# A change to a kernel

A Trainium2 kernel in raw Bass. Each change is traced through the code before it is run; then its result is given, and at the end why.

## The inputs

From the reference program:

~~~python
D_MODEL = 1024
BATCH = 1
SEQ = 1024
DEPTH = 1
HEAD_DIM = 64
N_HEADS_NSA = 8
N_KV_NSA = 2
GROUP = N_HEADS_NSA // N_KV_NSA
N_HEADS_FOX = 8
D_NSA = N_HEADS_NSA * HEAD_DIM
D_KV_NSA = N_KV_NSA * HEAD_DIM
D_FOX = N_HEADS_FOX * HEAD_DIM
CMP_BLOCK = 32
CMP_STRIDE = 16
CMP_RATIO = CMP_BLOCK // CMP_STRIDE
CMP_HIDDEN = 128
SLC_BLOCK = 64
TOP_N = 16
WINDOW = 512
NSA_Q_BLOCK = 64
Q_BLOCK = 128
ROPE_THETA = 500000.0
ROPE_DIM = HEAD_DIM // 4
D_FF = 2816
N_MOD = 9
RMS_EPS = 1e-6
NEG_INF = -1e30
FORCE_SCORE = 1e4
IN_SIZES = (D_NSA, D_KV_NSA, D_KV_NSA, D_KV_NSA, D_KV_NSA, D_KV_NSA, D_KV_NSA,
            3 * N_HEADS_NSA, D_FOX, D_FOX, D_FOX, N_HEADS_FOX, D_MODEL, D_MODEL)
D_IN = sum(IN_SIZES)
kernel_name = "macaron_nsa_fox_hybrid_adaln"
_drawn_inputs = setup_inputs
def setup_inputs(seed: int = 0) -> dict:
    key = jax.random.key(seed)
    ks = jax.random.split(key, 32)
    L, D = DEPTH, D_MODEL
    def w(k, shape, fan_in, mult=1.0):
        return jax.random.normal(k, shape, jnp.float32) * (mult * fan_in ** -0.5)
    def gain(k, shape):
        return 1.0 + 0.05 * jax.random.normal(k, shape, jnp.float32)
    return {
        'x': jax.random.normal(ks[0], (BATCH, SEQ, D), jnp.float32),
        'c': jax.random.normal(ks[1], (BATCH, D), jnp.float32),
        'positions': (jnp.arange(SEQ, dtype=jnp.int32)[None, :]
                      + jax.random.randint(ks[2], (BATCH, 1), 0, 1024, dtype=jnp.int32)),
        'w_ada': w(ks[3], (L, D, N_MOD * D), D, 0.5),
        'b_ada': 0.02 * jax.random.normal(ks[4], (L, N_MOD * D), jnp.float32),
        'g_ffn1': gain(ks[5], (L, D)),
        'w_gate1': w(ks[6], (L, D, D_FF), D),
        'w_up1': w(ks[7], (L, D, D_FF), D),
        'w_down1': w(ks[8], (L, D_FF, D), D_FF),
        'g_mix': gain(ks[9], (L, D)),
        'w_in': w(ks[10], (L, D, D_IN), D),
        'b_forget': 3.0 + 0.5 * jax.random.normal(ks[11], (L, N_HEADS_FOX), jnp.float32),
        'pe_ck': 0.5 * jax.random.normal(ks[12], (L, CMP_BLOCK, HEAD_DIM), jnp.float32),
        'w1_ck': w(ks[13], (L, CMP_BLOCK * HEAD_DIM, CMP_HIDDEN), CMP_BLOCK * HEAD_DIM),
        'w2_ck': w(ks[14], (L, CMP_HIDDEN, HEAD_DIM), CMP_HIDDEN),
        'pe_cv': 0.5 * jax.random.normal(ks[15], (L, CMP_BLOCK, HEAD_DIM), jnp.float32),
        'w1_cv': w(ks[16], (L, CMP_BLOCK * HEAD_DIM, CMP_HIDDEN), CMP_BLOCK * HEAD_DIM),
        'w2_cv': w(ks[17], (L, CMP_HIDDEN, HEAD_DIM), CMP_HIDDEN),
        'w_up_nsa': w(ks[18], (L, D_NSA, D), D_NSA),
        'w_up_fox': w(ks[19], (L, D_FOX, D), D_FOX),
        'w_o': w(ks[20], (L, D, D), D),
        'g_ffn2': gain(ks[21], (L, D)),
        'w_gate2': w(ks[22], (L, D, D_FF), D),
        'w_up2': w(ks[23], (L, D, D_FF), D),
        'w_down2': w(ks[24], (L, D_FF, D), D_FF),
        'g_final': gain(ks[25], (D,)),
    }
def setup_inputs(seed=0):
    import zlib
    import numpy as np
    out = dict(_drawn_inputs(seed))
    spreads = {}
    factors = {'b_ada': 3.886,
     'g_ffn1': 6.812,
     'g_mix': 8.0,
     'b_forget': 3.86,
     'pe_ck': 8.0,
     'w1_ck': 5.323,
     'w2_ck': 5.494,
     'g_ffn2': 7.317,
     'pe_cv': 6.234}
    for name, (base, spread) in spreads.items():
        noise = np.random.default_rng([zlib.crc32(name.encode()), seed]).standard_normal(out[name].shape)
        drawn = base * np.exp(spread * noise) if base else spread * noise
        out[name] = __import__('jax').numpy.asarray(drawn.astype(out[name].dtype))
    for name, factor in factors.items():
        out[name] = (out[name] * factor).astype(out[name].dtype)
    return out
~~~

## The kernel

This version passes the check below. Parts that the changes do not touch are left out, as marked.

~~~python
from contextlib import ExitStack
import concourse.bass as bass
from concourse import mybir
F32 = mybir.dt.float32
F32R = mybir.dt.float32r
BF16 = mybir.dt.bfloat16
I32 = mybir.dt.int32
ALU = mybir.AluOpType
ACT = mybir.ActivationFunctionType
AX = mybir.AxisListType
P = 128
D = 1024
T = 1024
NT = D // P
HALF = 512
NH = T // HALF
# ... lines 17 to 19 left out
N_MOD = 9
# ... lines 21 to 28 left out
SH1, SC1, GA1, SH2, SC2, GA2, SH3, SC3, GA3 = range(N_MOD)
def halves(h):
    return slice(h * HALF, (h + 1) * HALF)
# ... lines 32 to 63 left out
    bank, freed, owner, at = [], [], [None] * 4, 0
    for p, (u, r, k) in enumerate(A_PACKS):
        n = 1 if k * A_LEN[u][r] <= 4 else 2
        at = 0 if at + n > 4 else at
        before = [o for o in owner[at:at + n] if o is not None]
# ... lines 69 to 71 left out
        at = (at + n) % 4
    return bank, freed
def a_places():
    at, freed, live, seg, pos = [], [], [], 0, 0
    for s in range(A_ROWS):
        cols = a_len(s) * P
# ... lines 78 to 87 left out
A_PLACE, A_PLACE_FREED = a_places()
# ... lines 89 to 111 left out
GATE, UP = 0, 1
PAIRS = NF // 2
UNIT = (1, 7, 6, 2, 5, 4, 3)
PLAIN = [(0, b, 10 * r + k) for k in (1, 2) for r in (1, 2) for b in (GATE, UP)]
PRODUCTS = PLAIN + [(p, b, q) for p in range(1, PAIRS) for b in (GATE, UP) for q in UNIT]
AT = {e: g for g, e in enumerate(PRODUCTS)}
N_PROD = len(PRODUCTS)
SLOTS = [g if g < len(PLAIN) else UNIT.index(e[2]) for g, e in enumerate(PRODUCTS)]
BEFORE = [max((j for j in range(g) if SLOTS[j] == SLOTS[g]), default=None) for g in range(N_PROD)]
AHEAD = 6
PRELUDE = len(PLAIN)
# ... lines 123 to 126 left out
    at, step = {}, PRELUDE
# ... lines 128 to 146 left out
D_SUM_AT = [sum(D_SUM_OPS.get(j, 0) for j, _, _ in D_GROUPS[:g + 1]) for g in range(D_N)]
D_E = (16, 17, 26, 27, 0, 1, 2, 3, 4, 5, 6)
D_QUAD = {1: 1, 2: 3, 3: 2}
D_SUM = (7, 5, 6, 4)
# ... lines 151 to 157 stand in the diff
W_SUMS = {}
for p in range(1, PAIRS):
    for b in (GATE, UP):
        for n, early in ((3, 7), (1, 7), (2, 2 if p == 1 else 5), (4, 2)):
            if (p, b, n) not in FIRST_SUMS:
# ... lines 163 to 173 stand in the diff
def x_at_count(j):
# ... lines 175 to 200 left out
    name, at = {"M": ("ga", GA_AT), "V": ("tr", TR_AT) if j == 1 else ("ga", GA_AT), "F": ("lo", HI_OF), "R": ("rw", RW_AT)}[kind]
# ... lines 202 to 218 left out
O_SQ = [0, 1, 2, 3, 8, 9, 10, 11, 4, 5, 6, 7, 13, 15, 12, 14]
# ... lines 220 to 239 left out
def build(nc, aps, outs):
    ctx = ExitStack()
    with ctx:
        def sb(name, shape, dt=F32):
            return ctx.enter_context(nc.sbuf_tensor(name, shape, dt))
        def sem(name):
            return ctx.enter_context(nc.semaphore(name))
        KW = T
        ps = ctx.enter_context(nc.psum_tensor("ps", [P, 8, HALF], F32))
        ps_gate = ps[:, 0:2, :].rearrange("p a b -> p (a b)")
        ps_up = ps[:, 2:4, :].rearrange("p a b -> p (a b)")
        def ps_at(bank):
            return ps[:, bank, :]
# ... lines 253 to 260 left out
        f_r = nc.alloc_sbuf_tensor_at("f_r", [P, 28 * KW], F32, offset=r_at)
        def rt(at, n=1):
            tile, at = (r_main, at) if at < 28 else (r_z, at - 28)
            return tile[:, at * KW:(at + n) * KW]
        def ft(at, n=1):
            tile, at = (f_main, at) if at < 14 else (f_z, at - 14)
            return tile[:, at * KW:(at + n) * KW]
# ... lines 268 to 275 left out
        prod_hi_t = [rt(a)[:, 0:HALF] for a in slot_at]
        prod_lo_t = [rt(a)[:, HALF:T] for a in slot_at]
        pair_raw = [ft(8 + 2 * b, 2).rearrange("p (r c) -> p r c", r=2) for b in range(2)]
        quad_a = [{(i, j): pair_raw[b][:, i, halves(j)] for i in range(2) for j in range(2)} for b in range(2)]
        s3 = sb("s3", [P, HALF])
# ... lines 281 to 292 stand in the diff
        down_a = [(rt(a), rt(a + 1)) for a in (20, 24, 10)]
        down_a_raw = [ft(8), ft(9), ft(10)]
# ... lines 295 to 313 left out
        rstd_of = [ft(13), ft(16), ft(13), ft(11)]
        gains = sb("gains_sb", [P, 4, NT])
        b_ada = sb("b_ada_sb", [P, N_MOD, NT])
        mods = sb("mods", [P, N_MOD, NT])
        mods_half = sb("mods_half", [P, N_MOD, NT])
# ... lines 319 to 331 stand in the diff
        plain_raw = [ft(11), ft(11), ft(11)]
# ... lines 333 to 362 left out
        zero = sb("zero", [P, 1])
        ident_f = sb("ident_f", [P, P])
        gate_t = sb("gate_t", [P, NT, 24])
        rope_k = sb("rope_consts", [P, 2])
        pe2 = sb("pe2", [P, 2, 16])
        b_fg = sb("b_fg", [P, 1])
        w2_f = sb("w2_f", [P, 2, P])
# ... lines 370 to 403 left out
        part = ft(15)
        def scratch(name, shape, dt=F32):
            return nc.dram_tensor(name, shape, dt, kind="Internal").ap()
# ... lines 407 to 412 left out
        x_d = scratch("x_d", (NT, P, T))
        o_heads = [o_d[k].rearrange("n (e d) t -> (n e) d t", e=2) for k in range(2)]
        s_small = sem("small_in")
# ... lines 416 to 423 stand in the diff
        s_raw = sem("raw_out_up")
# ... lines 425 to 431 stand in the diff
            two = {n: [sem(f"f_{n}{k}") for k in range(2)] for n in ("row0", "raw")}
            return {**one, **two, "dg": [sem(f"f_dg{k}") for k in range(3)], "st": [sem(f"f_st{q}") for q in range(4)]}
        both = ffn_sems()
        fsem = [both, both]
# ... lines 436 to 445 left out
        fbase = [{**{n: f * (c + mix_counts.get(n, 0)) for n, c in once.items()}, "dg": [f * c for c in dg_once],
# ... lines 447 to 460 left out
        q_ = {n: sem(f"q_{n}") for n in
              ("const", "w", "rope", "pos", "sin", "own", "blk", "bh", "bl", "w2", "cmp",
               "gsg", "gtr", "gt", "frow", "fz", "fl", "cf", "cfd", "fe")}
# ... lines 464 to 485 left out
                e.wait_ge(osem["mm"], O_TILE_BEFORE[g] + 1)
# ... lines 487 to 511 left out
                e.wait_ge(nsem["sp"], SUM_P[k] + 4 * h + (0, 0, 1, 2, 0, 3)[n] + 1)
        a_of = {1: (0, 0), 2: (0, 1), 4: (1, 1), 5: (1, 0), 6: (0, 0), 3: (0, 1)}
        def source_of(g):
            p, b, q = PRODUCTS[g]
            if p == 0:
                return quad_a[b][q // 10 - 1, q % 10 - 1]
            return s3[:] if q == 7 else quad_a[b][a_of[q]]
# ... lines 519 to 536 left out
        def pair_loaded(e, f, p, b, row=1):
            s, z = fsem[f], fbase[f]
            if p == 0:
                e.wait_ge(s["row0"][b], z["row0"] + 16)
            if p > 0 or row == 1:
                e.wait_ge(s["raw"][b], z["raw"] + 16 * (p + 1))
        block = ctx.enter_context(nc.Block())
        w_pair = [(aps["wg1"], aps["wu1"]), (aps["wg2"], aps["wu2"])]
        w_even, w_odd = [aps["we1"], aps["we2"]], [aps["wo1"], aps["wo2"]]
        @block.sync
        def _(sp):
# ... lines 548 to 561 stand in the diff
                sp.dma_start(act_d[{1: 0, 3: 1, 2: 2}[q], p], act_q[q]).then_inc(s["st"][q], 16)
            def sum_stores(f, p):
                s, z = fsem[f], fbase[f]
# ... lines 565 to 583 left out
            def gate_up_loads(f, k):
# ... lines 585 to 630 left out
                if f == 0:
                    sp.dma_start(part_f.bitcast(I32), aps["pos"].partition_broadcast(P)).then_inc(q_["pos"], 16)
                sum_stores(f, last)
                down_load(f, 5)
# ... lines 635 to 641 stand in the diff
                        sp.wait_ge(s["st"][0], z["st"][0] + 64 * PAIRS)
                    sp.dma_start(x[:, n, :], aps["xT"][n] if f == 0 else x_d[n]).then_inc(s["xin"], 16)
                    if n in (3, 5):
                        down_load(f, 6 + n // 5)
                for g in range(8, D_N):
# ... lines 647 to 656 left out
                    if f == 0 and g == 39:
                        sp.wait_ge(both["wl"], mb["wl"] + 4)
                        sp.dma_start(plain_raw[VC_T], aps["wmix"][VC_T]).then_inc(m_["raw1"], 16)
# ... lines 660 to 662 left out
            def output(m):
# ... lines 664 to 678 stand in the diff
                sp.dma_start(pair_raw[u % 2], aps["wmix"][7 + 2 * u:9 + 2 * u].rearrange("r p c -> p r c")).then_inc(both["raw"][u % 2], 16)
# ... lines 680 to 861 left out
                output(m)
# ... lines 863 to 869 stand in the diff
            def exp_table():
                act.activation(warm[:], eps[:], ACT.Exp)
# ... lines 872 to 875 left out
                act.activation(sq_f[j % 3], x[:, X_POS[j % NT], halves(j // NT)], ACT.Square).then_inc(nsem["sq"], 1)
# ... lines 877 to 881 left out
                act.activation(sq_f[at % 3], x[:, j % NT, halves(j // NT)], ACT.Square).then_inc(nsem["sq"], 1)
            def std(k, h):
                s = nsem
                act.wait_ge(s["mm"], 2 * k + h + 1)
                act.activation(rstd_of[k][:, halves(h)], stat_of[k][h], ACT.Sqrt, bias=eps[:, 0:1],
                               scale=1.0 / D).then_inc(s["std"], 1)
# ... lines 888 to 895 stand in the diff
                               scale=nrm_a[:, k, n:n + 1]).then_inc(s["f"], 1)
            def x_high(k, q, i):
                s = nsem
                if q in (1, 2, 8, 3):
                    act.wait_ge(s["f"], 16 * k + 4 * X_ORDER.index(q) + i + 1)
                else:
                    if i == 0 and q in (4, 5):
                        act.wait_ge(both["mm"], mb["mm"] + M_PLAIN if k == 1 else fbase[k // 2]["mm"] + (4 if q == 4 else 8))
                    act.wait_ge(s["t"], x_sum_at(k, {7: 3, 6: 2, 5: 1, 4: 4}[q], i))
                act.copy(x_hi[k][q][:, i], chunk(q, i)).then_inc(s["hh"], 1)
            def weight_high(f, g):
                s, z = fsem[f], fbase[f]
                p, b, q = PRODUCTS[g]
                pair_loaded(act, f, p, b, 1 if q in (21, 22) else 0)
                if BEFORE[g] is not None:
                    act.wait_ge(s["mm"], z["mm"] + BEFORE[g] + 1)
                if p > 0 and q in (3, 5, 6, 7):
                    act.wait_ge(s["ws"], z["ws"] + W_SUM_AT[p, b, {7: 3, 5: 1, 6: 2, 3: 4}[q]])
                act.copy(prod_hi_t[SLOTS[g]], source_of(g)).then_inc(s["wh"], 1)
            def taken(f, g):
                s, z = fsem[f], fbase[f]
# ... lines 917 to 962 left out
            def plain_taken(f, i):
# ... lines 964 to 967 left out
                else:
# ... lines 969 to 975 stand in the diff
                plain_taken(f, 0)
# ... lines 977 to 998 left out
            def gate_up(f):
                for g in range(PRELUDE, N_PROD):
                    if g > PRELUDE + 2 and not late(g - 1):
                        taken(f, g - 1)
# ... lines 1003 to 1013 stand in the diff
                        for t in {2: (0,), 4: (1,), 3: (2,)}.get(q, ()):
# ... lines 1015 to 1316 left out
            def o_upper(og):
# ... lines 1318 to 1320 left out
                total, other, _ = o_part(og)
                act.copy(total, other).then_inc(asem["oa"], 1)
            def o_high(og):
                act.wait_ge(asem["oo"], og + 1)
# ... lines 1325 to 1348 stand in the diff
                plain_high(VC_T)
            down(0, 1, early_mix, mix_high)
            std(1, 1)
# ... lines 1352 to 1406 left out
            act.wait_ge(osem["mm"], O_LATE)
# ... lines 1408 to 1428 left out
        def _(pool):
# ... lines 1430 to 1445 left out
                pool.tensor_tensor(sum_p[h], sq_f[(j - 1) % 3] if n == 1 else sum_p[h], sq_f[j % 3], ALU.add).then_inc(s["sp"], 1)
# ... lines 1447 to 1452 left out
                pool.tensor_tensor(sum_p[0], sq_f[O_SQ.index(0) % 3] if j == 1 else sum_p[0], square, ALU.add).then_inc(s["sp"], 1)
# ... lines 1454 to 1469 left out
            def weight_low(f, g):
                s, z, slot = fsem[f], fbase[f], SLOTS[g]
                pool.wait_ge(s["wh"], z["wh"] + g + 1)
                pool.tensor_tensor(prod_lo_t[slot], source_of(g), prod_hi_t[slot].bitcast(F32), ALU.subtract).then_inc(s["wl"], 1)
# ... lines 1474 to 1487 left out
            def plain_low(e):
                for k in range(2):
                    pool.wait_ge(both["wh"], mb["wh"] + 2 * e + k + 1)
                    a = rt(plain_at[e][k])
                    pool.tensor_tensor(a[:, HALF:T], plain_raw[e][:, halves(k)], a[:, 0:HALF].bitcast(F32), ALU.subtract).then_inc(both["wl"], 1)
            def mix_weight_low(g):
                s = both
                pool.wait_ge(s["wh"], mb["wh"] + M_PLAIN + g + 1)
# ... lines 1496 to 1503 stand in the diff
                weight_low(0, g)
# ... lines 1505 to 1548 left out
                pool.tensor_tensor(o_w_lo[g], o_quad(*O_ORDER[g]), o_w_hi[g].bitcast(F32), ALU.subtract).then_inc(s["wl"], 1)
# ... lines 1550 to 1612 left out
        def _(dve):
# ... lines 1614 to 1635 left out
            def reciprocal(k, h):
                s = nsem
                r = rstd_of[k][:, halves(h)]
                dve.wait_ge(s["std"], 2 * k + h + 1)
                dve.reciprocal(r, r).then_inc(s["rstd"], 1)
            def shift_scale(k):
                sc = 3 * k + SC1
                dve.wait_ge(s_mods, MOD_AT[sc, 0])
                dve.scalar_tensor_tensor(nrm_a[:, k, :], mods[:, sc, :], 1.0, gains[:, k, :], ALU.add,
                                         ALU.mult).then_inc(nsem["ab"], 1)
            def x_low(k, q, i):
                s = nsem
                dve.wait_ge(s["hh"], HH[k] + x_count(q, i))
                dve.tensor_tensor(x_lo[k][q][:, i], chunk(q, i), x_hi[k][q][:, i].bitcast(F32), ALU.subtract).then_inc(s["hl"], 1)
# ... lines 1650 to 1692 left out
            def taken(f, g):
# ... lines 1694 to 1703 left out
                elif q == 5:
                    dve.tensor_tensor(p7, bank_b[b], p7, ALU.add).then_inc(s["c22"], 1)
                    if b == UP:
                        dve.wait_ge(s["c22"], z["c22"] + u + 1)
                        dve.wait_ge(s["sil"], z["sil"] + 4 * p + 2)
                        dve.tensor_tensor(act_q[3], act_q[3], p7, ALU.mult).then_inc(s["act"], 1)
                else:
                    i, n, bank = {2: (0, 1, bank_a), 4: (2, 3, bank_e), 3: (1, 4, bank_b)}[q]
                    dve.wait_ge(s["sil"], z["sil"] + 4 * p + n)
# ... lines 1713 to 1744 stand in the diff
            def plain_taken(f, i):
                s, z = fsem[f], fbase[f]
# ... lines 1747 to 1749 left out
                else:
                    dve.wait_ge(s["mm"], z["mm"] + AT[0, UP, (12, 22)[i - 2]] + 1)
                dve.wait_ge(s["sil"], z["sil"] + i + 1)
# ... lines 1753 to 1759 stand in the diff
                    t1_t3(k, i)
                weight_sum(f, 1, GATE, 3)
                weight_sum(f, 1, GATE, 1)
# ... lines 1763 to 1783 left out
            def gate_up(f):
                for g in range(PRELUDE, N_PROD):
                    if g > PRELUDE and g - 1 != AT[1, GATE, 6]:
# ... lines 1787 to 1793 stand in the diff
                        ada(p, 4 * b + UNIT.index(q))
                    if b == GATE:
                        for i in ({4: (0, 1), 3: (2, 3)} if p == 1 else {5: (0, 1), 3: (2, 3)}).get(q, ()):
# ... lines 1797 to 1812 left out
            def down_sums(f, g):
                s, z, (j, k, n), slot = fsem[f], fbase[f], D_GROUPS[g], g % 3
                e, raw, at = down_e(k, n), split2(down_w_raw[slot], n), z["ws"] + 8 * (PAIRS - 1) + D_SUM_AT[g]
# ... lines 1816 to 1830 left out
            def add_x(f, i, m, gate):
# ... lines 1832 to 1838 left out
                dve.scalar_tensor_tensor(xs, ps_at(D_BANKS[j][m]), gate[:, n:n + 1], xs, ALU.mult, ALU.add).then_inc(s["x"], 1)
            def rope_tables():
                steps = [0]
                def own(ins):
# ... lines 1843 to 1849 stand in the diff
                yield
# ... lines 1851 to 1868 left out
            def down(f, k, gate):
# ... lines 1870 to 1872 left out
                for g in range(3, D_N):
# ... lines 1874 to 1896 left out
                    if k == 1 and 36 <= g < 40:
                        for m in (2 * (g - 36), 2 * (g - 36) + 1):
                            x_low(1, (1, 2)[m // 4], m % 4)
                for m in range(4):
                    add_x(f, 6, m, gate)
# ... lines 1902 to 1926 stand in the diff
                dve.wait_ge(q_[name], n)
# ... lines 1928 to 2117 left out
                        dve.tensor_tensor(w2_lo[:], w2_f[:], w2_hi[:].bitcast(F32), ALU.subtract).then_inc(q_["w2"], 1)
# ... lines 2119 to 2248 left out
                dve.wait_ge(osem["mm"], O_AT[u, 5] + 1)
# ... lines 2250 to 2305 left out
            dve.wait_ge(nsem["rstd"], 2 * 3 + 2)
# ... lines 2307 to 2310 left out
        def _(pe):
            def stat(k, h):
# ... lines 2313 to 2315 left out
                pe.matmul(stat_of[k][h], ones_f[:], sum_p[h], start=True, stop=False)
                pe.matmul(stat_of[k][h], ones_f[:], sum_d, start=False, stop=True).then_inc(s["mm"], 1)
            def product3(out, w, wl, m, ml, start, stop):
# ... lines 2319 to 2359 stand in the diff
                pe.matmul(out, wh, lo, start=False, stop=False, skip_group_check=True)
                return pe.matmul(out, wl, hi, start=False, stop=stop, skip_group_check=True)
            def bank_ready(f, g):
                s, z = fsem[f], fbase[f]
# ... lines 2364 to 2369 left out
                elif q in (1, 7):
                    pe.wait_ge(s[("sil", "act")[b]], z[("sil", "act")[b]] + (4 * (p - 1) + (1 if q == 1 else 3)))
                if q in (2, 6):
                    pe.wait_ge(s["seed"], z["seed"] + u + 1)
                if q in (5, 4):
# ... lines 2375 to 2380 stand in the diff
                    if k == 2:
                        if h == 0:
                            pe.wait_ge(o_x[0], NT)
                            pe.wait_ge(o_x[1], o_added(4, 1))
# ... lines 2385 to 2393 stand in the diff
                                    g = AT[0, b, 10 * (r + 1) + part + 1]
# ... lines 2395 to 2401 left out
                            if k == 2 and (h, part, i) == (0, 0, 1):
                                stat(2, 1)
# ... lines 2404 to 2421 stand in the diff
                    down_ready(f, g)
# ... lines 2423 to 2432 left out
            def down_bank(f, norm, j, m):
                s, z = fsem[f], fbase[f]
# ... lines 2435 to 2441 stand in the diff
                    pe.wait_ge(s["x"], z["x"] + {6: 0, 5: 4, 4: 8, 3: 12, 2: 16}[j] + m + 1)
                    if j == 2 and m == 3:
                        pe.wait_ge(nsem["std"], 2 * norm + 1)
            def down_units(f, norm, units):
                for g, k, m in units:
# ... lines 2447 to 2451 left out
                    wh, wl = (t[:, c + m * P:c + (m + 1) * P] for t in (w_hi, w_lo))
# ... lines 2453 to 2470 left out
                pe.wait_ge(nsem["std"], 4)
# ... lines 2472 to 2728 left out
def layout(inputs):
    import numpy as np
    A = {k: np.asarray(v) for k, v in inputs.items()}
    cols = lambda w: np.ascontiguousarray(w.reshape(NT, P, -1, P).transpose(2, 1, 0, 3)).reshape(-1, P, D)
    out = {
        "xT": np.ascontiguousarray(A["x"][0].T).reshape(NT, P, T),
# ... lines 2735 to 2742 stand in the diff
    q_n, k_c, v_c, k_s, v_s, k_w, v_w, g_n, q_f, k_f, v_f, f_l, g_a, g_b = (w[:, at[i]:at[i + 1]] for i in range(14))
    gate_cols = np.zeros((D, P), w.dtype)
# ... lines 2745 to 2769 left out
def kernel(**inputs):
# ... lines 2771 to 2775 left out
    aps = {k[3:]: nc.dram_tensor(k, a.shape, mybir.dt.from_np(a.dtype), kind="ExternalInput").ap() for k, a in arrays.items()}
# ... lines 2777 to 2780 left out
~~~

## The check

Each version is built for the chip and then run in the instruction-level simulator with its race detector on. The run must end, and the outputs must be finite and agree with the reference within bounds. A version can fail by a data race, a semaphore race, a deadlock, NaN or inf, wrong values, a read of memory that it has not written, or a refusal by the build. The simulator fills memory that was never written with NaN and refuses most reads of bytes that still belong to an earlier tile.

## Change 1, to the kernel above

~~~diff
--- before.py
+++ after.py
@@ -151,7 +151,7 @@
 X_DONE = 4 * len(D_EVACS)
 X_POS = (4, 5, 6, 7, 0, 1, 2, 3)
 HL, HH = (0, 32, 64), (0, 32, 64)
-SQ = (0, NT, 3 * NT, 5 * NT)
+SQ = (0, 2 * NT, 4 * NT, 6 * NT)
 X_ORDER = (1, 2, 8, 3, 7, 6, 5, 4)
 X_SUMS = [(n, i) for i in range(4) for n in (1, 3)] + [(2, i) for i in range(4)] + [(4, i) for i in range(4)]
 FIRST_SUMS = [(1, GATE, n) for n in (3, 1, 2, 4)] + [(1, UP, n) for n in (3, 1)]
@@ -163,11 +163,14 @@
                 W_SUMS.setdefault(AT[p, b, 1] - early, []).append((p, b, n))
 W_SUM_ORDER = FIRST_SUMS + [e for g in sorted(W_SUMS) for e in W_SUMS[g]]
 W_SUM_AT = {e: k + 1 for k, e in enumerate(W_SUM_ORDER)}
-MOD_ORDER = (SC1, SH1, *range(2, N_MOD))
-MOD_STEPS = [(j, part) for j in MOD_ORDER for part in ((0, 1) if j in (GA1, GA3) else (0,))]
-MOD_AT = {e: k + 1 for k, e in enumerate(MOD_STEPS)}
-ADA_DVE = {SC1: (0, 2, 4, 5, 6, 7), SH1: (0, 2, 3, 4, 5, 6, 7)}
-ADA0 = len(ADA_DVE[SC1]) + len(ADA_DVE[SH1])
+MOD_STEPS = [(j, part) for j in range(2, N_MOD) for part in ((0, 1) if j in (GA1, GA3) else (0,))]
+MOD_AT = {e: NT + k + 1 for k, e in enumerate(MOD_STEPS)}
+MODS = NT + len(MOD_STEPS)
+ADA0 = NT
+ADA_ALL = ADA0 + NT * (N_MOD - 2)
+ADA_TILE = (20, 22, 24, 26, 4, 6, 12, 14)
+START = [("c", 0), ("r", 0)] + [("s", n) for n in range(NT)] + [("r", 1), ("c", 1)]
+START_AT = {e: k + 1 for k, e in enumerate(START)}
 def e_loaded(f, i):
     r = 2 + i
     return (16 * (1 + 2 * (N_MOD - 2)) if r < 4 else 16) + 16 * (f + 1)
@@ -281,12 +284,9 @@
         act_q = [ft(12 + q // 2)[:, halves(q % 2)] for q in range(4)]
         p7_up, p7_gate = ft(5)[:, 0:HALF], ft(5)[:, HALF:T]
         bank_a, bank_b, bank_e = [ps_at(0), ps_at(3)], [ps_at(1), ps_at(4)], [ps_at(2), ps_at(5)]
-        ada_first = f_r[:, 0:24 * KW].rearrange("p (q t) -> p q t", q=24)
-        ada_acc = [ps_gate, ps_up]
-        x_sq = [f_r[:, (8 + n) * KW:(9 + n) * KW] for n in range(NT)]
-        ada_sum = [f_r[:, (24 + j) * KW:(25 + j) * KW] for j in range(2)]
+        ada_first = [f_r[:, a * KW:(a + 2) * KW].rearrange("p (s t) -> p s t", s=2) for a in ADA_TILE]
+        x_sq = [f_r[:, 10 * KW + k * HALF:10 * KW + (k + 1) * HALF] for k in range(4)]
         ada_raw = [ft(r) for r in range(4)]
-        ada_sb = ft(4)
         def split2(tile, n=2):
             return tile[:, 0:n * HALF].rearrange("p (k c) -> p k c", k=n)
         down_w = [(rt(a), rt(a + 1)) for a in (18, 22, 8)]
@@ -319,13 +319,15 @@
         c_raw = sb("c_raw", [P, NT])
         c_act = sb("c_act", [P, NT])
         nrm_a = sb("nrm_a", [P, 3, NT])
+        b_one = sb("b_one", [P, NT])
+        rs = sb("rs", [P, NT])
         warm = sb("warm", [P, 1])
         ones_f = sb("ones_f", [P, P])
         ones_r = sb("ones_r", [P, P], F32R)
         eps = sb("eps", [P, 1])
-        ps_mod0, ps_mod1 = ps[:, 4, 0:NT], ps[:, 5, 0:NT]
+        ps_sq, ps_r = ps[:, 4, 0:NT], ps_at(5)
+        ps_sh = ps[:, 5, 0:NT]
         ps_stat = ps[:, 6:8, :].rearrange("p a b -> p (a b)")
-        ps_mod = ps[:, 2, 0:NT]
         stat_of = [[ps_at(1 if k in (1, 3) and h == 0 else 6 + h) for h in range(NH)] for k in range(4)]
         rope_s, rope_c = ft(13), ft(12)
         ang, turns, part_f = ft(15), ft(16), ft(18)
@@ -416,8 +418,8 @@
         s_x = [sem(f"x_in{n}") for n in range(NT // 2)]
         s_ada = [sem(f"ada_in{r}") for r in range(8)]
         s_ada_used = sem("ada_used")
-        s_x_sq = sem("x_squares_paired")
-        s_mod_mm = sem("mod_mm")
+        s_sq_used = sem("x_squares_used")
+        s_start = sem("first_on_pe")
         s_mods = sem("mods_done")
         s_c = sem("c_act")
         s_const = sem("const")
@@ -425,7 +427,7 @@
         s_spill = [sem(f"x_spilled{h}") for h in range(NH)]
         s_out = sem("out_done")
         nsem = {n: sem(f"n_{n}") for n in ("sq", "sp", "sd", "mm", "std", "rstd", "u", "f", "hh", "hl", "ab", "t")}
-        s_ada_sb = sem("ada_sum_in_sbuf")
+        s_root = sem("first_root_inverse")
         def ffn_sems():
             one = {n: sem(f"f_{n}") for n in ("wh", "wl", "mm", "ws", "half", "seed", "p7", "u3", "c22", "sil", "act",
                                                  "dh", "dl", "ah", "al", "dn", "x", "xin", "ts")}
@@ -548,14 +550,12 @@
             sp.dma_start(c_raw[:], aps["c"]).then_inc(s_small, 16)
             sp.dma_start(b_ada[:], aps["b_ada"]).then_inc(s_small, 16)
             sp.dma_start(gains[:], aps["gains"]).then_inc(s_small, 16)
-            for tile, name in ((rope_k, "rope_k"), (pe2, "pe2"), (b_fg, "b_fg"), (w2_f, "w2")):
-                sp.dma_start(tile[:], aps[name]).then_inc(s_small, 16)
             def pair_load(f, p, b):
                 sp.dma_start(pair_raw[b], w_pair[f][b][2 * p:2 * p + 2].rearrange("r p c -> p r c")).then_inc(fsem[f]["raw"][b], 16)
             def pair_row(f, b, row):
                 sp.dma_start(pair_raw[b][:, row], w_pair[f][b][row]).then_inc(fsem[f][("row0", "raw")[row]][b], 16)
             def ada(j, m):
-                sp.dma_start(ada_raw[m % 4], aps["w_ada"][m * P:(m + 1) * P, j * D:(j + 1) * D]).then_inc(s_ada[m % 4], 16)
+                sp.dma_start(ada_raw[m % 4], aps["ada"][NT * (j - 2) + m]).then_inc(s_ada[m % 4], 16)
             def act_store(f, p, q):
                 s, z = fsem[f], fbase[f]
                 sp.wait_ge(s["act"], z["act"] + 4 * p + ACT_ORDER[p].index(q) + 1)
@@ -635,7 +635,7 @@
             def down_loads(f, k, stores=False):
                 s, z = fsem[f], fbase[f]
                 if f == 0:
-                    sp.wait_ge(s_mod_mm, N_MOD)
+                    sp.wait_ge(s_ada_used, ADA_ALL)
                 sp.wait_ge(nsem["hl"], HL[k] + 4 * len(X_ORDER))
                 for n in range(NT):
                     if n == 6:
@@ -664,15 +664,24 @@
                 n, h, signal, count = FINAL[m]
                 sp.wait_ge((s_fin_a, s_fin_d)[signal], count)
                 sp.dma_start(outs["outT"][n, :, halves(h)], x[:, n, halves(h)]).then_inc(s_out, 16)
-            for i in range(4):
-                sp.dma_start(x[:, 2 * i:2 * i + 2, :], aps["xT"][2 * i:2 * i + 2].rearrange("n p t -> p n t")).then_inc(s_x[i], 16)
-            for j in (SC1, SH1):
-                for i in range(4):
-                    sp.dma_start(ada_first[:, 16 * j + 2 * i:16 * j + 2 * i + 2, :],
-                                 aps["w_ada"][2 * i * P:(2 * i + 2) * P, j * D:(j + 1) * D].rearrange("(r p) c -> p r c", p=P)).then_inc(s_ada[4 * j + i], 16)
+            def x_first(h):
+                for i in range(2):
+                    sp.dma_start(x[:, 4 * i:4 * i + 4, halves(h)], aps["xT"][4 * i:4 * i + 4, :, halves(h)].rearrange("n p t -> p n t")
+                                 ).then_inc(s_x[2 * h + i], 16)
+            def ada_start(n):
+                sp.dma_start(ada_first[n], aps["ada0"][n]).then_inc(s_ada[n], 16)
+            x_first(0)
+            ada_start(0)
             for row in range(2):
                 for b in (GATE, UP):
                     pair_row(0, b, row)
+            for n in range(1, 6):
+                ada_start(n)
+            x_first(1)
+            ada_start(6)
+            ada_start(7)
+            for tile, name in ((rope_k, "rope_k"), (pe2, "pe2"), (b_fg, "b_fg"), (w2_f, "w2")):
+                sp.dma_start(tile[:], aps[name]).then_inc(q_["pos"], 16)
             gate_up_loads(0, 0)
             down_loads(0, 0)
             def mix_pair(u):
@@ -863,7 +872,7 @@
             sp.wait_ge(s_out, 256)
         @block.scalar
         def _(act):
-            act.wait_ge(s_small, 112)
+            act.wait_ge(s_small, 48)
             act.activation(c_act[:], c_raw[:], ACT.Silu).then_inc(s_c, 1)
             def root_table():
                 act.activation(warm[:], eps[:], ACT.Sqrt)
@@ -888,8 +897,11 @@
             def shifted(k, m):
                 s = nsem
                 n, h = SOURCE[m]
-                if m == 0:
-                    act.wait_ge(s["ab"], k + 1)
+                if k == 0:
+                    act.wait_ge(s["ab"], n + 1)
+                    act.wait_ge(s_mods, n + 1)
+                elif m == 0:
+                    act.wait_ge(s["ab"], NT + k)
                     act.wait_ge(s_mods, MOD_AT[3 * k + SH1, 0])
                 act.wait_ge(s["u"], 16 * k + m + 1)
                 act.activation(x[:, n, halves(h)], x[:, n, halves(h)], ACT.Identity, bias=mods[:, 3 * k + SH1, n:n + 1],
@@ -969,7 +981,10 @@
                     act.wait_ge(s["mm"], z["mm"] + AT[0, GATE, (12, 22)[i - 2]] + 1)
                 act.activation(act_q[q], ps_at((0, 1, 4, 5)[i]), ACT.Silu).then_inc(s["sil"], 1)
             def first_pair(f, k):
-                for m in range(4 + k // 2, 16):
+                if k == 0:
+                    shifted(0, NT)
+                    act.wait_ge(s_ada_used, ADA0)
+                for m in range(NT if k == 0 else 5, 16):
                     if k == 2 or m + 1 < 16:
                         shifted(k, m if k == 2 else m + 1)
                     x_high(k, X_ORDER[m // 4], m % 4)
@@ -1003,11 +1018,6 @@
                     if late(g - 4):
                         taken(f, g - 4)
                     p, b, q = PRODUCTS[g]
-                    if f == 0 and 2 <= p <= 8 and (b, q) == (UP, 4):
-                        if p > 2:
-                            act.wait_ge(s_mod_mm, p)
-                        act.wait_ge(s_ada_used, ADA0 + 8 * (p - 1))
-                        act.copy(ada_sb, ps_stat).then_inc(s_ada_sb, 1)
                     for j in HI_AT.get(g, ()):
                         weight_high(f, j)
                     if p == PAIRS - 1 and b == UP:
@@ -1325,24 +1335,39 @@
                 if 2 <= og < 2 * NT:
                     act.wait_ge(s_stored[og % 2], 32 * (og // 2))
                 act.copy(o_out(og)[0], o_part(og)[0]).then_inc(asem["oh"], 1)
+            def square_first(j):
+                h, n = divmod(j, NT)
+                act.wait_ge(s_x[2 * h + n // 4], 16)
+                if j == 11:
+                    act.wait_ge(nsem["mm"], 1)
+                elif j >= 4:
+                    act.wait_ge(s_sq_used, j - 3 - (j > 11))
+                act.activation(x_sq[j % 4], x[:, n, halves(h)], ACT.Square).then_inc(nsem["sq"], 1)
+            def root_first(h):
+                act.wait_ge(nsem["mm"], h + 1)
+                act.activation(rs[:, 4 * h:4 * h + 4], ps_sq[:, 4 * h:4 * h + 4], ACT.Sqrt, bias=eps[:, 0:1],
+                               scale=1.0 / D).then_inc(nsem["std"], 1)
+            def spread_first(h):
+                act.wait_ge(s_start, START_AT["r", h])
+                act.copy(rstd_of[0][:, halves(h)], ps_r).then_inc(nsem["rstd"], 1)
             act.wait_ge(s_const, 3)
             root_table()
+            for j in range(NT):
+                square_first(j)
+            root_first(0)
+            spread_first(0)
             for n in range(NT):
-                act.wait_ge(s_x[n // 2], 16)
-                act.activation(x_sq[n], x[:, n, :], ACT.Square).then_inc(nsem["sq"], 1)
-            std(0, 0)
-            std(0, 1)
-            for g in range(2):
-                weight_high(0, g)
-            shifted(0, 0)
-            for i in range(4):
-                shifted(0, i + 1)
-                x_high(0, 1, i)
-                if i == 0:
-                    for g in range(2, 4):
+                shifted(0, n)
+                x_high(0, (1, 2)[n // 4], n % 4)
+                if n == 0:
+                    for g in range(PRELUDE):
                         weight_high(0, g)
-            for g in range(4, PRELUDE):
-                weight_high(0, g)
+                if n in (4, 5):
+                    for j in range(NT + 4 * (n - 4), NT + 4 * (n - 3)):
+                        square_first(j)
+                if n == 6:
+                    root_first(1)
+            spread_first(1)
             first_pair(0, 0)
             gate_up(0)
             def mix_high():
@@ -1496,8 +1521,9 @@
                 pool.tensor_tensor(m_lo[g % M_RING], mix_source(g), m_hi[g % M_RING].bitcast(F32), ALU.subtract).then_inc(s["wl"], 1)
             for m in range(NT):
                 scaled_x(0, m)
-            for g in range(PRELUDE):
-                weight_low(0, g)
+                if m < 4:
+                    weight_low(0, 2 * m)
+                    weight_low(0, 2 * m + 1)
             for m in range(NT, 16):
                 scaled_x(0, m)
             for g in range(PRELUDE, N_PROD):
@@ -1713,32 +1739,28 @@
                     dve.tensor_tensor(act_q[i], bank[b], act_q[i], ALU.mult).then_inc(s["act"], 1)
             def ada(p, m):
                 dve.wait_ge(s_ada[m % 4], 16 * (1 + 2 * (p - 2) + m // 4 + 1))
-                if m == 0:
-                    if p > 2:
-                        dve.wait_ge(s_ada_sb, p - 2)
-                    dve.tensor_scalar(ps_stat, ada_raw[0], c_act[:, 0:1], None, ALU.mult).then_inc(s_ada_used, 1)
-                else:
-                    dve.wait_ge(s_ada_used, ADA0 + 8 * (p - 2) + m)
-                    dve.scalar_tensor_tensor(ps_stat, ada_raw[m % 4], c_act[:, m:m + 1], ps_stat, ALU.mult, ALU.add).then_inc(s_ada_used, 1)
-            def ada_start(j, m):
-                w, ms = ada_first[:, 16 * j + m, :], ADA_DVE[j]
-                at = ms.index(m)
-                dve.wait_ge(s_ada[4 * j + m // 2], 16)
-                if at == 0:
-                    dve.tensor_scalar(ada_acc[j], w, c_act[:, m:m + 1], None, ALU.mult).then_inc(s_ada_used, 1)
-                else:
-                    dve.wait_ge(s_ada_used, at + (0 if j == SC1 else len(ADA_DVE[SC1])))
-                    out = ada_sum[j] if m == ms[-1] else ada_acc[j]
-                    dve.scalar_tensor_tensor(out, w, c_act[:, m:m + 1], ada_acc[j], ALU.mult, ALU.add).then_inc(s_ada_used, 1)
-            def squares_paired(i):
-                dve.wait_ge(nsem["sq"], 2 * i + 2)
-                dve.tensor_tensor(x_sq[2 * i], x_sq[2 * i], x_sq[2 * i + 1], ALU.add).then_inc(s_x_sq, 1)
-            def mod_start(j, out):
-                dve.wait_ge(s_mod_mm, MOD_ORDER.index(j) + 1)
-                dve.tensor_copy(mods[:, j, :], out).then_inc(s_mods, 1)
-            def mod(j, out):
-                dve.wait_ge(s_mod_mm, j + 1)
-                dve.tensor_tensor(mods[:, j, :], out, b_ada[:, j, :], ALU.add).then_inc(s_mods, 1)
+                if (p, m) == (2, 0):
+                    dve.wait_ge(s_start, START_AT["c", 1])
+                dve.scalar_tensor_tensor(ada_raw[m % 4], ada_raw[m % 4], 1.0, ps_stat, ALU.mult, ALU.mult,
+                                         accum_out=mods[:, p, m:m + 1]).then_inc(s_ada_used, 1)
+            def ada_scale(n):
+                dve.wait_ge(s_ada[n], 16)
+                if n == 0:
+                    dve.wait_ge(s_start, START_AT["c", 0])
+                w = ada_first[n][:, 0]
+                dve.scalar_tensor_tensor(w, w, 1.0, ps_stat, ALU.mult, ALU.mult, accum_out=mods[:, SC1, n:n + 1]).then_inc(s_ada_used, 1)
+                dve.wait_ge(s_ada_used, n + 1)
+                dve.scalar_tensor_tensor(nrm_a[:, 0, n:n + 1], mods[:, SC1, n:n + 1], b_one[:, n:n + 1], gains[:, 0, n:n + 1], ALU.add,
+                                         ALU.mult).then_inc(nsem["ab"], 1)
+            def ada_shift(n):
+                dve.wait_ge(s_start, START_AT["s", n])
+                dve.tensor_tensor(mods[:, SH1, n:n + 1], ps_sh[:, n:n + 1], b_ada[:, SH1, n:n + 1], ALU.add).then_inc(s_mods, 1)
+            def reciprocal_first(h):
+                dve.wait_ge(nsem["std"], h + 1)
+                dve.reciprocal(rs[:, 4 * h:4 * h + 4], rs[:, 4 * h:4 * h + 4]).then_inc(s_root, 1)
+            def mod(j):
+                dve.wait_ge(s_ada_used, ADA0 + NT * (j - 1))
+                dve.tensor_tensor(mods[:, j, :], mods[:, j, :], b_ada[:, j, :], ALU.add).then_inc(s_mods, 1)
                 if j in (GA1, GA3):
                     dve.wait_ge(s_mods, MOD_AT[j, 0])
                     dve.tensor_scalar(mods_half[:, j, :], mods[:, j, :], 0.5, None, ALU.mult).then_inc(s_mods, 1)
@@ -1753,7 +1775,7 @@
                 dve.tensor_tensor(act_q[q], ps_at((2, 3, 6, 7)[i]), act_q[q], ALU.mult).then_inc(s["act"], 1)
             def first_pair(f, k):
                 for q in (2, 8):
-                    for i in range(1 if (k, q) == (2, 2) else 0, 4):
+                    for i in range(4 if (k, q) == (0, 2) else 1 if q == 2 else 0, 4):
                         x_low(k, q, i)
                 for i in range(4):
                     x_low(k, 3, i)
@@ -1787,7 +1809,7 @@
                         taken(f, g - 1)
                     p, b, q = PRODUCTS[g]
                     if f == 0 and 3 <= p <= 9 and (b, q) == (GATE, 1):
-                        mod(p - 1, ps_mod)
+                        mod(p - 1)
                     for e in W_SUMS.get(g, ()):
                         weight_sum(f, *e)
                     if f == 0 and 2 <= p <= 8 and UNIT.index(q) < 4:
@@ -1843,7 +1865,7 @@
                     steps[0] += 1
                     ins.then_inc(q_["own"], 1)
                     dve.wait_ge(q_["own"], steps[0])
-                dve.wait_ge(q_["pos"], 16)
+                dve.wait_ge(q_["pos"], 80)
                 own(dve.tensor_copy(ang, part_f.bitcast(I32)))
                 yield
                 own(dve.tensor_scalar(ang, ang, rope_k[:, 0:1], 1.0, ALU.mult, ALU.mult))
@@ -1902,25 +1924,23 @@
                 square_sum(k, 14)
                 square_sum(k, 15)
                 reciprocal(k, 1)
-            dve.wait_ge(s_c, 1)
-            for i in range(4):
-                squares_paired(i)
-            ada_start(SC1, 0)
-            ada_start(SC1, 2)
-            reciprocal(0, 0)
-            for m in range(4, NT):
-                ada_start(SC1, m)
-            for m in ADA_DVE[SH1]:
-                ada_start(SH1, m)
-            mod_start(SC1, ps_mod0)
-            shift_scale(0)
-            mod_start(SH1, ps_mod1)
-            for i in range(4):
-                x_low(0, 1, i)
-            reciprocal(0, 1)
+            dve.wait_ge(s_small, 48)
+            dve.tensor_scalar(b_one[:], b_ada[:, SC1, :], 1.0, None, ALU.add).then_inc(s_root, 1)
+            reciprocal_first(0)
+            ada_scale(0)
+            ada_shift(0)
+            x_low(0, 1, 0)
+            for n in range(1, NT):
+                ada_scale(n)
+                ada_shift(n)
+                if n > 1:
+                    x_low(0, (1, 2)[(n - 1) // 4], (n - 1) % 4)
+                if n == 7:
+                    reciprocal_first(1)
+            x_low(0, 2, 3)
             first_pair(0, 0)
             gate_up(0)
-            dve.wait_ge(s_mods, len(MOD_STEPS))
+            dve.wait_ge(s_mods, MODS)
             down(0, 1, mods_half[:, GA1, :])
             def own(name, n, ins):
                 ins.then_inc(q_[name], 1)
@@ -2319,41 +2339,46 @@
                 pe.matmul(out, w, m, start=start, stop=False)
                 pe.matmul(out, w, ml, start=False, stop=False)
                 return pe.matmul(out, wl, m, start=False, stop=stop)
-            def mod_mm(out, total):
+            def spread_c(k):
                 for m in range(NT):
-                    mm = pe.matmul(out[:, m:m + 1], total[:, m * P:(m + 1) * P], ones_f[:, 0:1], start=True, stop=True)
-                mm.then_inc(s_mod_mm, 1)
+                    mm = pe.matmul(ps_stat[:, m * P:(m + 1) * P], c_act[:, m:m + 1].to_broadcast([P, P]), ident_f[:], start=True, stop=True)
+                mm.then_inc(s_start, 1)
+            def stat_first(j):
+                h, n = divmod(j, NT)
+                pe.wait_ge(nsem["sq"], j + 1)
+                for b in range(4):
+                    mm = pe.matmul(ps_sq[:, 4 * h + b:4 * h + b + 1], x_sq[j % 4][:, b * P:(b + 1) * P], ones_f[:, 0:1], start=False,
+                                   stop=n == NT - 1, skip_group_check=True)
+                if n == NT - 1:
+                    mm.then_inc(nsem["mm"], 1)
+                else:
+                    mm.then_inc(s_sq_used, 1)
+            def spread_root(h):
+                pe.wait_ge(s_root, h + 2)
+                if h == 1:
+                    pe.wait_ge(s_mods, NT)
+                for b in range(4):
+                    mm = pe.matmul(ps_r[:, b * P:(b + 1) * P], rs[:, 4 * h + b:4 * h + b + 1].to_broadcast([P, P]), ident_f[:], start=True, stop=True)
+                mm.then_inc(s_start, 1)
+            def ada_shift(n):
+                pe.wait_ge(s_ada[n], 16)
+                if n == 1:
+                    pe.wait_ge(nsem["rstd"], 1)
+                elif n > 1:
+                    pe.wait_ge(s_mods, n)
+                for k in range(NT):
+                    mm = pe.matmul(ps_sh[:, n:n + 1], ada_first[n][:, 1, k * P:(k + 1) * P], c_act[:, k:k + 1], start=k == 0, stop=k == NT - 1,
+                                   skip_group_check=True)
+                mm.then_inc(s_start, 1)
             pe.wait_ge(s_const, 3)
-            def stat_first(i):
-                pe.wait_ge(s_x_sq, i + 1)
-                for h in range(NH):
-                    mm = pe.matmul(stat_of[0][h], ones_f[:], x_sq[2 * i][:, halves(h)], start=i == 0, stop=i == 3)
-                    if i == 3:
-                        mm.then_inc(nsem["mm"], 1)
-            def ada_mm(out, j, k):
-                pe.wait_ge(s_ada[4 * j + k // 2], 16)
-                for m in range(NT):
-                    mm = pe.matmul(out[:, m:m + 1], ada_first[:, 16 * j + k, m * P:(m + 1) * P], c_act[:, k:k + 1], start=False,
-                                   stop=False, skip_group_check=True)
-                return mm
-            def ada_total(out, j):
-                pe.wait_ge(s_ada_used, len(ADA_DVE[SC1]) + (len(ADA_DVE[SH1]) if j == SH1 else 0))
-                for m in range(NT):
-                    mm = pe.matmul(out[:, m:m + 1], ada_sum[j][:, m * P:(m + 1) * P], ones_f[:, 0:1], start=False,
-                                   stop=True, skip_group_check=True)
-                return mm
-            for i in range(4):
-                stat_first(i)
+            pe.wait_ge(q_["const"], 3)
             pe.wait_ge(s_c, 1)
-            pe.wait_ge(q_["const"], 3)
-            for j, out in ((SC1, ps_mod0), (SH1, ps_mod1)):
-                pe.matmul(out, ident_f[:], b_ada[:, j, :], start=True, stop=False, skip_group_check=True)
-            ada_mm(ps_mod0, SC1, 1)
-            ada_mm(ps_mod0, SC1, 3)
-            ada_mm(ps_mod1, SH1, 1)
-            ada_total(ps_mod0, SC1).then_inc(s_mod_mm, 1)
-            ada_total(ps_mod1, SH1).then_inc(s_mod_mm, 1)
-            pe.wait_ge(nsem["std"], 2)
+            spread_c(0)
+            pe.matmul(ps_sq, ident_f[:], zero[:, 0:1].to_broadcast([P, NT]), start=True, stop=False, skip_group_check=True)
+            for j in range(NT):
+                stat_first(j)
+            spread_root(0)
+            ada_shift(0)
             def piece(g, q, k, out, start, stop):
                 wh, wl, hi, lo = prod_hi[SLOTS[g]][:, k], prod_lo[SLOTS[g]][:, k], x_hi[0][q][:, k], x_lo[0][q][:, k]
                 pe.matmul(out, wh, hi, start=start, stop=False, skip_group_check=True)
@@ -2375,6 +2400,16 @@
                     pe.wait_ge(s["u3"], z["u3"] + u + 1)
                 if q == 3:
                     pe.wait_ge(s["c22"], z["c22"] + u + 1)
+            def first_between(n):
+                if n == 1:
+                    ada_shift(1)
+                if n in (5, 6):
+                    for j in range(NT + 4 * (n - 5), NT + 4 * (n - 4)):
+                        stat_first(j)
+                if 1 <= n < NT - 1:
+                    ada_shift(n + 1)
+                if n == 7:
+                    spread_root(1)
             def gate_up(f, k):
                 s, z = fsem[f], fbase[f]
                 for h in range(NH):
@@ -2385,9 +2420,15 @@
                         else:
                             pe.wait_ge(nsem["std"], 2 * k + 2)
                             pe.wait_ge(o_x[1], NT)
+                    if (k, h) == (0, 1):
+                        pe.wait_ge(nsem["rstd"], 2)
+                        pe.wait_ge(s_mods, NT)
+                        pe.wait_ge(s_ada_used, ADA0)
                     for part in range(2):
                         q = ((1, 2), (8, 3))[h][part]
                         for i in range(4):
+                            if (k, h) == (0, 0):
+                                first_between(4 * part + i)
                             pe.wait_ge(nsem["hl"], HL[k] + x_count(q, i))
                             for r in range(2):
                                 for b in (GATE, UP):
@@ -2404,18 +2445,15 @@
                 for g in range(PRELUDE, N_PROD):
                     p, b, q = PRODUCTS[g]
                     bank_ready(f, g)
-                    if f == 0 and 3 <= p <= 9 and (b, q) == (GATE, 7):
-                        pe.wait_ge(s_mods, MOD_AT[p - 1, 0])
+                    if f == 0 and (p, b, q) == (1, UP, 1):
+                        pe.wait_ge(s["act"], z["act"] + 4)
+                        spread_c(1)
                     out = {1: bank_a, 2: bank_a, 7: bank_e, 4: bank_e}.get(q, bank_b)[b]
                     for i in range(4):
                         if p == 1 and b == GATE:
                             pe.wait_ge(nsem["hl"], HL[k] + x_count(q, i))
                         mm = piece(g, q, i, out, q in (1, 7) and i == 0, i == 3)
                     mm.then_inc(s["mm"], 1)
-                    if f == 0 and 2 <= p <= 8 and (b, q) == (UP, 4):
-                        pe.wait_ge(s_ada_sb, p - 1)
-                        pe.wait_ge(s["sil"], z["sil"] + 4 * p + 3)
-                        mod_mm(ps_mod, ada_sb)
             def down(f, norm):
                 s, z = fsem[f], fbase[f]
                 for g in range(D_N - 2):
@@ -2435,7 +2473,7 @@
                 if j in (1, 7):
                     n = m if j == 1 else 4 + m
                     if n == 0 and f == 0:
-                        pe.wait_ge(s_ada_sb, N_MOD - 2)
+                        pe.wait_ge(s_ada_used, ADA_ALL)
                     if n >= 2:
                         pe.wait_ge(s["sil" if n < 5 else "act"], z["sil" if n < 5 else "act"] + 4 * (PAIRS - 1) + (0, 0, 1, 4, 3, 1, 3, 4)[n])
                 else:
@@ -2735,8 +2773,11 @@
         "c": np.ascontiguousarray(A["c"].reshape(NT, P).T),
         "b_ada": np.ascontiguousarray(A["b_ada"][0].reshape(N_MOD, NT, P).transpose(2, 0, 1)),
         "gains": np.ascontiguousarray(np.stack([A["g_ffn1"][0], A["g_mix"][0], A["g_ffn2"][0], A["g_final"]]).reshape(4, NT, P).transpose(2, 0, 1)),
-        "w_ada": A["w_ada"][0],
     }
+    wa = A["w_ada"][0]
+    out["ada"] = wa[:, 2 * D:].T.reshape(NT * (N_MOD - 2), P, D)
+    scale_t = wa[:, SC1 * D:(SC1 + 1) * D].T.reshape(NT, P, D)
+    out["ada0"] = np.stack([scale_t, cols(wa[:, SH1 * D:(SH1 + 1) * D])], 2)
     w = A["w_in"][0]
     sizes = (512,) + (128,) * 6 + (24, 512, 512, 512, 8, 1024, 1024)
     at = np.cumsum((0,) + sizes)
~~~

### Trace

1. The diff, in order.
- `SQ` becomes (0,16,32,48) slots of squares for norm 0. `MOD_STEPS` starts at 2, `MOD_AT` is offset by NT=8, and `ADA0`=8, `ADA_ALL`=64, `ADA_TILE`, `START` and `START_AT` are new.
- `ada_first` is now eight two-row tiles in f_r. `x_sq` is four half-rows at rows 10 and 11.
- New `b_one` and `rs` are small. `ps_sq` is bank 4 columns 0:8, `ps_r` is all of bank 5, `ps_sh` is bank 5 columns 0:8, and `ps_stat` stays in banks 6 and 7.
- Semaphores `s_sq_used`, `s_start` and `s_root` replace three old ones.
- sync: small loads move to `q_["pos"]`, x loads by half, and `ada_start(n)` loads `ada0[n]`.
- scalar: `square_first`, `root_first`, `spread_first`, a new opening order, and the ada copy is removed.
- gpsimd: `weight_low` is interleaved with the first four `scaled_x` calls.
- vector: `ada`, `ada_scale`, `ada_shift`, `reciprocal_first`, `mod`, and a new opening.
- tensor: `spread_c`, `stat_first`, `spread_root`, `ada_shift`, `first_between`, and new waits in `gate_up` and `down_bank`.
- layout: `ada` and `ada0`.

2. `START_AT` values: c0=1, r0=2, s0..s7=3..10, r1=11, c1=12. The PE order is `spread_c(0)`, `spread_root(0)`, `ada_shift(0)`, the shifts 1 to 7 in `first_between(1..6)`, `spread_root(1)` in `first_between(7)`, then `spread_c(1)`. The increments reach 1,2,3..10,11,12, matching the names.

3. Layout shapes. `scale_t` is (8,128,1024) and so is the `cols` result; stacking on axis 2 gives (8,128,2,1024), so `aps["ada0"][n]` is [P,2,D] and matches the tile. `spread_c` has a stationary of c_act column m broadcast and an identity moving operand: out[i,j]=c[j], the row that `ada_scale` needs. `stat_first` puts tokens on partitions, `rs` is per token, and `spread_root` turns it back into a row. The values agree.

4. Does the square ring of four hold? j=4..7 wait `s_sq_used` 1..4. PE j=0..6 gives 7 and j=7 goes to `nsem["mm"]`. j=8,9,10 wait 5,6,7; j=11 waits `mm`≥1, the reader of slot 3 at j=7; j=12 waits 12-3-1=8, which stat 8 supplies; j=15 waits 11, stat 11. Each wait names its slot's last reader.

5. Accumulation in bank 4. The zero matmul with `start=True` clears the bits and writes columns 0:8; every later one has `start=False` and adds onto zero. Stats 8..15 write bank 4 after `root_first(0)` read it: PE reaches `first_between(5)` only past `hl` for index 4, which needs ACT's `x_high`, issued behind `root_first(0)` on a strict FIFO. Its completion is also behind `nsem["std"]`≥1, awaited by `reciprocal_first(0)` on the way to `s_root`≥2. Ordered.

6. Bank 5 has three uses, taken in turn. `spread_root(0)` waits `s_root`≥2 and writes all 512 columns of `ps_r`, raising `s_start` to 2. ACT then runs `act.wait_ge(s_start, START_AT["r", h])`, value 2, and `act.copy(rstd_of[0][:, halves(h)], ps_r)`, which reads columns 0:512 and raises `nsem["rstd"]` to 1.

7. What holds PE's next instruction away from that read? `ada_shift(0)` follows directly. Its only wait is `pe.wait_ge(s_ada[n], 16)`, with n=0. The line `pe.wait_ge(nsem["rstd"], 1)` stands under `if n == 1`, and `elif n > 1` takes the `s_mods` wait. So for n=0 eight matmuls write `ps_sh[:, 0:1]`, which is bank 5 column 0 on all 128 partitions, the same words as `ps_r[:, 0]`.

8. Could another path order them? `s_ada[0]` is a DMA count and says nothing of ACT. The earlier PE waits (`s_const`, `q_["const"]`, `s_c`, `nsem["sq"]`, `s_root`) all come before the ACT copy can start, since that copy needs `s_start`≥2 from PE itself. PE does not wait for ACT between `spread_root(0)` and `ada_shift(0)`. The ACT read and the PE write are therefore unordered in both directions: ACT may read column 0 before or after the overwrite. The Trainium skill, on PSUM, says that a TensorE write and a ScalarE read of one bank and quadrant at once is a collision, even at disjoint columns; here even the column is shared.

9. Do the other shifts have the cover? For n=1 the DVE read of column 0 must be finished. `first_between(1)` follows the wait for `hl` of index 0; that comes from `x_low(0,1,0)` behind `hh`, `f`, and ACT's `s_mods`≥1. Covered. For n=2..7 `s_mods`≥n covers the previous read. `spread_root(1)` waits `s_mods`≥8. Only n=0 lacks it.

10. Could a deadlock come first? ACT's opening copies need PE's stats 0..7 and `spread_root(0)`, which needs DVE's `reciprocal_first(0)`, the second DVE instruction; it needs `std`≥1 from ACT. DVE's `ada_shift(6)` needs PE's shift 6, issued in `first_between(5)` after stats 8..11, whose squares ACT issues after n=4. Stats 12..15 follow squares issued after n=5. `root_first(1)` comes after n=6, and `reciprocal_first(1)` at DVE n=7 sits before nothing it needs. No cycle.

11. `b_one` is written by DVE and read in `ada_scale(0)` behind `s_ada_used`≥1, an increment of a later DVE instruction on the in-order engine. A weaker point than step 7, but not a failure shown.

12. Later uses. `gate_up` at h=1 waits `rstd`≥2, `s_mods`≥8 and `s_ada_used`≥8 before banks 4 to 7. `spread_c(1)` waits for the four products of pair 0, and `ada(2,0)` waits c1. `mod(j)` waits 8(j-1)+8, so 16 for j=2, which is both start and first set. `down_bank` waits 64. These agree.

13. Operands: `ps_stat` is the only PSUM tensor input of the DVE forms, and the PSUM outputs are fp32 from PE. Legal.

14. The unordered pair of step 7 exists on every schedule, in the opening of the kernel and before any output. The forecast is a data race in PSUM bank 5, between the ACT copy of `ps_r` and the matmuls of `ada_shift(0)`.

Verdict before the run: it fails with a data race (chance of passing: 4 in 100).

### Result

The version failed with a data race.

~~~text
PsumBankConflict: PSUM bank conflict (core 0): Activation READ(ps) and the earlier PE WRITE(ps) both use PSUM bank 5, partitions 0-31, and nothing orders them: the earlier instruction is PE instruction #53 and engine Activation is only synchronized with PE instructions through #45.
Prior Instruction I-12851 :  PE Matmult out=[dt.float32@ps_set+2560:[[4096, 128], [1, 1]]] in=[dt.float32@c_act_set+7:[[8, 128], [1, 1]], dt.float32@f_r_51_set+22400:[[28672, 128], [1, 128]]] start_tensor_calc=False stop_tensor_calc=True tile_size=(128, 128) tile_position=(0, 0)  update:S[first_on_pe]++1
Current Instruction I-1566 : ACT TensorCopy wait:S[first_on_pe]>=2 out=[dt.float32@f_main_set+13312:[[14336, 128], [1, 512]]] in=[dt.float32@ps_set+2560:[[4096, 128], [1, 512]]]  update:S[n_rstd]++1
~~~

## Trying a fix

Step 7 found it: PE #53, reading `c_act` column 7 and `f_r` offset 22400, ends `ada_shift(0)`; #45 ends `spread_root(0)`, which the ACT copy awaits. The `rstd` wait belongs at n=0; `s_mods` ≥ n then covers every later n.

~~~diff
--- before.py
+++ after.py
@@ -2363,7 +2363,7 @@
             def ada_shift(n):
                 pe.wait_ge(s_ada[n], 16)
-                if n == 1:
+                if n == 0:
                     pe.wait_ge(nsem["rstd"], 1)
-                elif n > 1:
+                else:
                     pe.wait_ge(s_mods, n)
                 for k in range(NT):
~~~

The first shift now starts after ACT's copy of `ps_r`. That copy needs only `s_start` ≥ 2, raised earlier by `spread_root(0)`, so no wait cycle arises. At n=1 the wait is for DVE's read of column 0, which `hl` already implied. No count changes. The remaining risk is a second fault hidden behind this early one, above all in the reuse of `f_r` rows by tiles whose places are left out. Chance of passing: 77 in 100.

The patched version passed the check.

The run confirms that the `rstd` wait at n=0 removes the reported conflict and that no second fault stood behind it under the check; the patched version was not run on a chip. It cures the fault, and the rest of the change stands.

## Why change 1 failed

The rule comes from the message and from the Trainium skill's PSUM page: a TensorE write and a ScalarE read of one bank and quadrant must be kept apart. Before the change, bank 5 held `ps_mod1` in the opening, which DVE read behind `s_mod_mm`; ACT's root read the statistics in banks 6 and 7. A chip is exposed too: overlap raises `PSUM_COLLISION`, and even without overlap column 0 of the spread root can be overwritten before it is copied. How often that happens is not run.

The trace in hindsight. The forecast was right, by the true cause. Steps 7 and 8 decided it.

Step 1 is false in "slots of squares for norm 0": `SQ` has four entries, and entry 0 stays 0; the others become 16, 32 and 48. The same step lists `ADA0` among the new names, but the old code defined it too, with the value 13. Step 13 is false in "`ps_stat` is the only PSUM tensor input of the DVE forms": DVE's `ada_shift` also reads `ps_sh[:, n:n+1]`, still one PSUM input per instruction.

Step 11's doubt about `b_one` did not become a failure: the patched version keeps that write and read as they were, and it passed. It also keeps the square ring and the opening order of steps 4 and 10, apart from the moved wait, so its pass agrees with their finding of no ring overwrite and no deadlock.

To carry over. When two engines use one PSUM bank and quadrant in turn, check that each access is ordered after the other engine's last one, whichever columns they touch. Where a loop carries the guarding wait, look at which loop index it is attached to.
